# A change to a kernel

A Trainium2 kernel in Tile. Each change is traced through the code before it is run; then its result is given, and at the end why.

## The inputs

From the reference program:

~~~python
D_MODEL = 1024
BATCH = 1
SEQ = 1024
DEPTH = 2
A_HEAD_DIM = 64
A_Q_HEADS = 8
A_KV_HEADS = 2
WINDOW = 128
ROPE_THETA = 10000.0
B_HEADS = 4
B_HEAD_DIM = 128
B_CONV = 4
B_CHUNK = 64
LRU_WIDTH = D_MODEL
LRU_BLOCKS = 4
LRU_CONV = 4
LRU_C = 8.0
D_FF = 4 * D_MODEL
A_Q_W = A_Q_HEADS * A_HEAD_DIM
A_KV_W = A_KV_HEADS * A_HEAD_DIM
B_W = B_HEADS * B_HEAD_DIM
HYB_SPLITS = (A_Q_W, A_KV_W, A_KV_W, 3 * B_W, B_W, B_HEADS, B_HEADS)
HYB_PROJ = A_Q_W + 2 * A_KV_W + 4 * B_W + 2 * B_HEADS
MIX_W = A_Q_W + B_W
N_HYB = (DEPTH + 1) // 2
N_REC = DEPTH // 2
DN_ALPHA = (2 * DEPTH) ** 0.25
DN_BETA = (8 * DEPTH) ** -0.25
LN_EPS = 1e-5
NORM_EPS = 1e-6
kernel_name = 'hybrid_swa_deltanet_rglru_deepnorm_trunk'
~~~

The reference program's inputs, by name, type and shape:

~~~text
x: float32 [1, 1024, 1024]
hyb_w_in: float32 [1, 1024, 2824]
hyb_sinks: float32 [1, 8]
hyb_conv_w: float32 [1, 4, 1536]
hyb_a_log: float32 [1, 4]
hyb_dt_bias: float32 [1, 4]
hyb_norm_w: float32 [1, 128]
hyb_w_out: float32 [1, 1024, 1024]
rec_w_in: float32 [1, 1024, 2048]
rec_conv_w: float32 [1, 4, 1024]
rec_conv_b: float32 [1, 1024]
rec_w_a: float32 [1, 4, 256, 256]
rec_b_a: float32 [1, 1024]
rec_w_x: float32 [1, 4, 256, 256]
rec_b_x: float32 [1, 1024]
rec_lambda: float32 [1, 1024]
rec_w_out: float32 [1, 1024, 1024]
ln1_g: float32 [2, 1024]
ln1_b: float32 [2, 1024]
mlp_w1: float32 [2, 1024, 4096]
mlp_w2: float32 [2, 4096, 1024]
ln2_g: float32 [2, 1024]
ln2_b: float32 [2, 1024]
~~~

## The kernel

This version passes the check below. Parts that the changes do not touch are left out, as marked.

~~~python
from contextlib import ExitStack
import numpy as np
import concourse.bass as bass
from concourse import mybir
from concourse._compat import with_exitstack
F32 = mybir.dt.float32
F32R = mybir.dt.float32r
I32 = mybir.dt.int32
AF = mybir.ActivationFunctionType
ALU = mybir.AluOpType
AX = mybir.AxisListType
PSUM = bass.MemoryType.PSUM
P = 128
D = 1024
T = 1024
CH = 512
# ... lines 17 to 35 stand in the diff
    V, G, S, PE = nc.vector, nc.gpsimd, nc.scalar, nc.tensor
    cpool = ctx.enter_context(tc.tile_pool(name="cpool", bufs=1))
    gpool = ctx.enter_context(tc.tile_pool(name="gpool", bufs=14))
    wpool = ctx.enter_context(tc.tile_pool(name="wpool", bufs=2))
    tpool = ctx.enter_context(tc.tile_pool(name="tpool", bufs=14))
    pmm = ctx.enter_context(tc.tile_pool(name="pmm", bufs=4, space=PSUM))
    pmx = ctx.enter_context(tc.tile_pool(name="pmx", bufs=4, space=PSUM))
    dpool = ctx.enter_context(tc.tile_pool(name="dpool", bufs=1, space=bass.MemoryType.DRAM))
    uid = [0]
    def nm(s):
        uid[0] += 1
        return f"{s}_{uid[0]}"
    def gran(dt=F32):
# ... lines 49 to 54 stand in the diff
        return pmm.tile([P, 512], F32, tag="mm", name=nm("mm"))
    def mx_ps():
        return pmx.tile([P, 512], F32, tag="mx", name=nm("mx"))
    def v4(a):
        return a.rearrange("p (a b) -> p a b", a=4)
    def bc_last(a, n):
# ... lines 61 to 78 stand in the diff
    nsink, nexpa, rcs, rcn, hba, hbx = (kc[:, a:a + n] for a, n in
                                         ((0, 8), (8, 4), (12, 8), (20, 8), (28, 8), (36, 8)))
    V.tensor_scalar(nsink, W["sinks"], -1.0, None, ALU.mult)
    S.activation(nexpa, W["alog"], AF.Exp)
    V.tensor_scalar(nexpa, nexpa, -1.0, None, ALU.mult)
    V.tensor_scalar(hba, W["rba"], 0.5, None, ALU.mult)
    V.tensor_scalar(hbx, W["rbx"], 0.5, None, ALU.mult)
    scp = {}
    def softplus(o, x, n):
        t = cpool.tile([P, 6, 16], F32, name=nm("spt"), tag="spt")[:, :, :n]
        ab, e, d, z, z2, p = (t[:, i, :] for i in range(6))
        V.scalar_tensor_tensor(ab, x, -1.0, x, ALU.mult, ALU.max)
        S.activation(e, ab, AF.Exp, scale=-1.0)
        V.tensor_scalar(d, e, 2.0, None, ALU.add)
# ... lines 93 to 96 left out
        for k in (15, 13, 11, 9, 7, 5, 3):
            V.scalar_tensor_tensor(p, p, 1.0 / k, z2, ALU.add, ALU.mult)
# ... lines 99 to 101 left out
    def rsqrt(w, x, t, scale=1.0):
        V.tensor_scalar(w.bitcast(I32), x.bitcast(I32), -0.5, RSQRT_MAGIC, ALU.mult, ALU.add)
        c = 1.0
        for _ in range(3):
# ... lines 106 to 110 left out
            V.scalar_tensor_tensor(w, t, 3.0 * c * c, w, ALU.subtract, ALU.mult)
            c = -2.0 * c * c * c
        V.tensor_scalar(w, w, scale / c, None, ALU.mult)
    nlam = kc[:, 44:52]
    V.tensor_scalar(nlam, W["lam"], -1.0, None, ALU.mult)
    softplus(rcs, nlam, 8)
    V.tensor_scalar(rcn, rcs, 4.0, None, ALU.mult)
    V.tensor_scalar(rcs, rcs, -4.0, None, ALU.mult)
    wcount = [0]
    def wblock(src, n=1024):
        st = wpool.tile([P, 1024], F32, tag="ws", name=nm("ws"), bufs=3)[:, :n]
        nc.sync.dma_start(st, src)
# ... lines 123 to 128 stand in the diff
            S.copy(h, st)
        if wcount[0] % 4 == 0:
            G.tensor_tensor(l, st, h, ALU.subtract)
# ... lines 132 to 160 stand in the diff
                              I["xT"][:, 2 * k2:2 * k2 + 2, c * CH:(c + 1) * CH])
            for j in range(2):
# ... lines 163 to 178 stand in the diff
                for t in range(NT):
                    a, b = t * P, (t + 1) * P
                    mm3(ps[t][:, :n], x.h(k, a, b), x.l(k, a, b), wh[:, j * n:(j + 1) * n],
                        wl[:, j * n:(j + 1) * n], k == 0, k == nk - 1)
            yield ps
    gb = {}
    def load_gb(which):
        t = gran()
        nc.scalar.dma_start(t[:, :1024], I["ln"][2 * which:2 * which + 1, :].to_broadcast([P, 1024]))
        nc.scalar.dma_start(t[:, 1024:], I["ln"][2 * which + 1:2 * which + 2, :].to_broadcast([P, 1024]))
        return t
    def layernorm(v, g, yT, n):
        st = cpool.tile([P, 24], F32, tag="lns", name=nm("lns"), bufs=4)
# ... lines 192 to 194 left out
        V.tensor_scalar(st[:, 14:15], st[:, 13:14], LN_EPS, None, ALU.add)
        rsqrt(st[:, 15:16], st[:, 14:15], st[:, 16:17])
        V.scalar_tensor_tensor(v, v, st[:, 12:13], g[:, :1024], ALU.subtract, ALU.mult)
        V.scalar_tensor_tensor(v, v, st[:, 15:16], g[:, 1024:], ALU.mult, ALU.add)
        if yT is not None:
            for q in range(2):
                ps = mx_ps()
                for k in range(4):
                    f = (4 * q + k) * P
                    PE.transpose(ps[:, k * P:(k + 1) * P], v[:, f:f + P], ident)
                h, l = yT.quad(q, n)
                split_ps(h, l, v4(ps))
    def ytile(yg, n):
        return yg[n // 2][:, (n % 2) * 1024:(n % 2 + 1) * 1024]
    def mlp(layer, c, yT, yg):
        w1, w2 = I[f"w1_{layer}"], I[f"w2_{layer}"]
        for e in range(8):
# ... lines 212 to 221 stand in the diff
                sh.append(h)
                sl.append(l)
                yield
            for half in range(2):
                ps = [mm_ps() for _ in range(NT)]
                for p in range(2):
                    wh, wl = wblock(w2[(e * 2 + half) * 2 + p])
                    for j in range(2):
                        f = 2 * p + j
                        for n in range(NT):
                            a, b = n * P, (n + 1) * P
                            mm3(ps[n], sh[f][:, a:b], sl[f][:, a:b], wh[:, j * 512:(j + 1) * 512],
                                wl[:, j * 512:(j + 1) * 512], f == 0, f == 3)
                    if p == 1:
                        for n in range(NT):
                            y = ytile(yg, n)[:, half * 512:(half + 1) * 512]
                            if e == 0:
                                V.scalar_tensor_tensor(y, y, ALPHA, ps[n], ALU.mult, ALU.add)
# ... lines 240 to 247 stand in the diff
            for ps in proj_tm([w[half * 4 + i] for i in range(4)], oT, 512):
                yield
            for n in range(NT):
                y = ytile(yg, n)[:, half * 512:(half + 1) * 512]
# ... lines 252 to 276 stand in the diff
        xv = x.rearrange("p (h d) -> p h d", d=32)
        av = a.rearrange("p (h d) -> p h d", d=32)
        bv = b.rearrange("p (h d) -> p h d", d=32)
        G.tensor_tensor(av, xv, cs, ALU.mult)
        V.tensor_tensor(bv, xv, sn, ALU.mult)
# ... lines 282 to 293 stand in the diff
        qT = a
# ... lines 295 to 305 stand in the diff
        mx, nmx, den, es = (sc[:, i * 8:(i + 1) * 8] for i in range(4))
        yield
        pm = []
        for gp in range(2):
            ps = [mx_ps().rearrange("p (g k) -> p g k", g=2) for _ in range(2)]
            for g2 in range(2):
                g = 2 * gp + g2
                for i, (kk, _) in enumerate(keys):
                    for h in range(2):
# ... lines 315 to 321 stand in the diff
                                           ALU.add, ALU.max, mx[:, i:i + 1])
                pm.append(pt)
        V.scalar_tensor_tensor(nmx, mx, -0.125, nsink, ALU.mult, ALU.min)
        V.tensor_tensor(es, W["sinks"], nmx, ALU.add)
        S.activation(es, es, AF.Exp)
        yield
        for m in range(4):
            for g2 in range(2):
                i = 2 * (2 * (m // 2) + g2) + m % 2
                S.activation(pm[m][:, g2, :w], pm[m][:, g2, :w], AF.Exp, bias=nmx[:, i:i + 1], scale=0.125,
                             accum_out=den[:, i:i + 1])
# ... lines 333 to 366 stand in the diff
    def delta_scalars(c, st):
        t = cpool.tile([P, 5, 4, NT], F32, tag="dsc", name=nm("dsc"), bufs=2)
        bl = st["ba"][:, :, 0:4].rearrange("p n h -> p h n")
        al = st["ba"][:, :, 4:8].rearrange("p n h -> p h n")
        beta, g, eG, et, el = (t[:, i] for i in range(5))
        S.activation(beta, bl, AF.Tanh, scale=0.5)
        V.tensor_scalar(beta, beta, 0.5, 0.5, ALU.mult, ALU.add)
        V.tensor_tensor(g, al, bc_last(W["dt"], NT), ALU.add)
        gf = g.rearrange("p h n -> p (h n)")
        softplus(gf, gf, 16)
        V.tensor_tensor(g, g, bc_last(nexpa, NT), ALU.mult)
        ps = mx_ps()
        for i, m in enumerate((U, M1, ones)):
            PE.matmul(ps[:, i * 16:(i + 1) * 16], m, gf, start=True, stop=True)
        S.activation(t[:, 2:5].rearrange("p a h n -> p (a h n)"), ps[:, :48], AF.Exp)
        st["beta"], st["g"], st["eG"], st["et"], st["el"] = beta, g, eG, et, el
# ... lines 383 to 390 stand in the diff
        else:
            G.tensor_scalar(y, raw[:, 0:512], wt(0), bias, ALU.mult, ALU.add)
        G.tensor_tensor(y, y, tmp, ALU.add)
        for j in range(2, 4):
            V.scalar_tensor_tensor(y, raw[:, j:j + 512], wt(j), y, ALU.mult, ALU.add)
    def head_front(c, h, x, d):
        for j, name in enumerate("kqv"):
            ps = proj_fm(I["hin_fm"][h * 4 + j], x)
            i = h * 3 + j
            raw = t2w()
            if c == 0:
                G.memset(raw[:, 0:3], 0.0)
            else:
                G.tensor_copy(raw[:, 0:3], halo[:, i, :])
# ... lines 405 to 413 stand in the diff
            yield
    def head_mid(c, h, st, d, oT, x):
        k, q, vv = d["k"], d["q"], d["v"]
        beta, g, eG, et, el, neG = (st[n][:, h, :] for n in ("beta", "g", "eG", "et", "el", "neG"))
# ... lines 418 to 493 stand in the diff
        for n in range(NT):
            a = slice(n * P, (n + 1) * P)
            pt = mx_ps()
            first = c == 0 and n == 0
            R = sv[:, a]
            if not first:
                PE.matmul(pt[:, 0:P], k[:, a], Sh, start=True, stop=True)
                PE.matmul(pt[:, P:2 * P], q[:, a], Sh, start=True, stop=True)
                V.scalar_tensor_tensor(R, pt[:, 0:P], neG[:, n:n + 1], R, ALU.mult, ALU.add)
                S.activation(O[:, a], pt[:, P:2 * P], AF.Copy, scale=eG[:, n:n + 1])
            PE.matmul(pt[:, 2 * P:3 * P], X[:, a], R, start=True, stop=True)
            S.activation(vt[:, a], pt[:, 2 * P:3 * P], AF.Copy, scale=bb[:, n:n + 1])
            PE.matmul(pt[:, 0:P], kt[:, a], vt[:, a], start=True, stop=True)
            PE.matmul(pt[:, 3 * P:], QK[:, a], vt[:, a], start=True, stop=True)
            if first:
                V.tensor_copy(Sh, pt[:, 0:P])
                V.tensor_copy(O[:, a], pt[:, 3 * P:])
            else:
                V.scalar_tensor_tensor(Sh, Sh, el[:, n:n + 1], pt[:, 0:P], ALU.mult, ALU.add)
# ... lines 513 to 519 stand in the diff
        for n in range(NT):
            a = slice(n * P, (n + 1) * P)
            S.activation(M[:, a], O[:, a], AF.Square, accum_out=sso[:, n:n + 1])
        rq = rho[:, 4:8]
        V.tensor_tensor(v2, sso, rq, ALU.mult)
        V.tensor_tensor(v2, v2, rq, ALU.mult)
        V.tensor_scalar(v2, v2, 1.0 / (128.0 * 128.0), EPS, ALU.mult, ALU.add)
        rsqrt(rs, v2, tmp[:, 0:4], scale=0.5 * 128.0 ** -0.5)
        V.tensor_tensor(rs, rs, rq, ALU.mult)
        G.tensor_tensor(v4(O), v4(O), bc_last(rs, P), ALU.mult)
        ps = mx_ps()
        for n in range(NT):
            a = slice(n * P, (n + 1) * P)
            PE.transpose(ps[:, a], O[:, a], ident)
        V.scalar_tensor_tensor(z, ps, W["nw"], z, ALU.mult, ALU.mult)
        S.copy(oT.h(4 + h), z)
        V.tensor_tensor(oT.l(4 + h), z, oT.h(4 + h), ALU.subtract)
        yield
    rhalo = cpool.tile([P, 8, 3], F32, name="rhalo")
    rlast = cpool.tile([P, 8], F32, name="rlast")
    def rec_block(c, b, x, hT):
        xc, xch, xcl = [], [], []
        for j in range(2):
            i = 2 * b + j
            ps = proj_fm(I["rin"][4 * b + j], x)
            raw = t2w()
            if c == 0:
                G.memset(raw[:, 0:3], 0.0)
            else:
                G.tensor_copy(raw[:, 0:3], rhalo[:, i, :])
            S.copy(raw[:, 3:515], ps)
            if c == 0:
# ... lines 552 to 560 stand in the diff
            xch.append(h)
            xcl.append(l)
            yield
        wh, wl = wblock(I["rg"][b])
        whv = wh.rearrange("p (g k c) -> p g k c", g=2, k=2)
        wlv = wl.rearrange("p (g k c) -> p g k c", g=2, k=2)
        for j in range(2):
            i = 2 * b + j
            gp = []
            for g in range(2):
# ... lines 571 to 574 left out
                gp.append(ps)
            r, a = t2(), t2()
            S.activation(r, gp[0], AF.Tanh, bias=hba[:, i:i + 1], scale=0.5)
            iv = t2()
            S.activation(iv, gp[1], AF.Tanh, bias=hbx[:, i:i + 1], scale=0.5)
            S.activation(a, r, AF.Exp, bias=rcs[:, i:i + 1], scale=rcs[:, i:i + 1])
# ... lines 581 to 593 left out
            ps = proj_fm(I["rin"][4 * b + 2 + j], x)
            g2 = t2()
            S.activation(g2, ps, AF.Square)
            V.scalar_tensor_tensor(g2, g2, 1.0 / GELU_C, ps, ALU.add, ALU.mult)
            S.activation(g2, g2, AF.Tanh, scale=GELU_C * GELU_S)
            V.scalar_tensor_tensor(g2, g2, 1.0, ps, ALU.add, ALU.mult)
            V.scalar_tensor_tensor(g2, g2, 0.5, hh, ALU.mult, ALU.mult)
            S.copy(hT.h(i), g2)
            V.tensor_tensor(hT.l(i), g2, hT.h(i), ALU.subtract)
            yield
    def run(gen):
        for _ in gen:
            pass
    def weave(main, side, n_main, n_side):
        done = 0
        for i, _ in enumerate(main):
            want = (i + 1) * n_side / n_main
            while side is not None and done < want:
                if next(side, "end") == "end":
                    side = None
# ... lines 614 to 653 stand in the diff
            y = ytile(yg, n)
            layernorm(y, g, yT, n)
# ... lines 656 to 687 stand in the diff
def _tm(w, width):
    k, n = w.shape
    return np.ascontiguousarray(
        w.reshape(k // 256, 2, P, n // width, width).transpose(3, 0, 2, 1, 4).reshape(-1, P, 2 * width))
def _layout(inputs):
    a = {k: np.asarray(v) for k, v in inputs.items()}
    r = {}
    x = a["x"][0]
    r["x"] = np.ascontiguousarray(x)
    r["xT"] = np.ascontiguousarray(x.T.reshape(KT, P, T).transpose(1, 0, 2))
    w = a["hyb_w_in"][0]
    qc = np.array([(kv * 4 + g) * 64 + d for g in range(4) for kv in range(2) for d in range(64)])
    r["hin_q"] = _tm(w[:, qc], 512)
    r["hin_kv"] = _tm(np.concatenate([w[:, 512:768], w[:, 2816:2824]], axis=1), 264)
    qkv = w[:, 768:2304]
    cols, taps = [], []
    for h in range(4):
        for off in (512, 0, 1024):
            cols.append(768 + off + h * P + np.arange(P))
# ... lines 707 to 726 left out
    def put(name, v):
        o, n = SM[name]
        sm[:, o:o + n] = v
# ... lines 730 to 735 left out
    for n, k in (("rcb", "rec_conv_b"), ("rba", "rec_b_a"), ("rbx", "rec_b_x"), ("lam", "rec_lambda")):
        put(n, a[k][0].reshape(8, P).T)
    r["small"] = sm
    r["consts"] = _consts()
    return r
def _consts():
    c = np.zeros((P, CM_W), np.float32)
    i = np.arange(P)
    def put(name, v):
        o, n = CM[name]
        c[:, o:o + n] = v
    put("ident", np.eye(P))
    put("U", i[:, None] <= i[None, :])
    put("M1", i[:, None] > i[None, :])
    q, k = i[:, None], i[None, :]
    put("amask", np.concatenate([np.where(k > q, 0.0, NEG), np.where(k <= q, 0.0, NEG)], axis=1))
    half = 32
    f = np.float32
    inv = f(10000.0) ** (-np.arange(half, dtype=f) / f(half))
# ... lines 755 to 763 stand in the diff
    import concourse.tile as _tile
    from concourse.bass_utils import run_bass_kernel_spmd as _run
    nc = _bacc.Bacc("TRN2", target_bir_lowering=False, num_devices=1)
    arrays = _layout(inputs)
    aps = {k: nc.dram_tensor(k, v.shape, mybir.dt.from_np(v.dtype), kind="ExternalInput").ap()
           for k, v in arrays.items()}
    out = nc.dram_tensor("out", (T, D), F32, kind="ExternalOutput").ap()
# ... lines 771 to 773 left out
    return r.results[0]["out"].reshape(1, T, D)
~~~

## The check

Each version is built for the chip and then run in the instruction-level simulator with its race detector on. The run must end, and the outputs must be finite and agree with the reference within bounds. A version can fail by a data race, a semaphore race, a deadlock, NaN or inf, wrong values, a read of memory that it has not written, or a refusal by the build. The simulator fills memory that was never written with NaN and refuses most reads of bytes that still belong to an earlier tile. Tile gives a tile its slot at its first write; tiles of one tag take their slots in the order in which the code first writes them, while other ready work may be reordered; a deadlock over slots is found when the kernel is built.

## Change 1, to the kernel above

~~~diff
--- before.py
+++ after.py
@@ -17,19 +17,22 @@
 NT = CH // P
 KT = D // P
 ALPHA = 4 ** 0.25
+LEAD = 60
+LAG = 3
 LN_EPS = 1e-5
 EPS = 1e-6
 NEG = -1.0e30
 RSQRT_MAGIC = 1597463007.0
 GELU_C = 0.044715
 GELU_S = 0.7978845608028654
-LEVELS = (1, 2, 4, 8, 16, 32, 64)
+LEVELS = (2, 4, 8, 16)
 SM = dict(sinks=(0, 8), alog=(8, 4), dt=(12, 4), nw=(16, 1), hcw=(17, 48), rcw=(65, 32), rcb=(97, 8),
           rba=(105, 8), rbx=(113, 8), lam=(121, 8))
 SM_W = 129
-CM = dict(ident=(0, 128), U=(128, 128), M1=(256, 128), amask=(384, 256), cos=(640, 256), sin=(896, 256))
-CM_LVL = 1152
-CM_W = CM_LVL + len(LEVELS) * 128
+CM = dict(ident=(0, 128), U=(128, 128), M1=(256, 128), amask=(384, 256), cos=(640, 256), sin=(896, 256),
+          blk=(1152, 128), nm1=(1280, 32), eye=(1312, 32))
+CM_LVL = 1344
+CM_W = CM_LVL + len(LEVELS) * 32
 @with_exitstack
 def trunk(ctx: ExitStack, tc, I, out):
     nc = tc.nc
@@ -49,6 +52,8 @@
         return gpool.tile([P, 2048], dt, tag="g", name=nm("g"))
     def t2(dt=F32):
         return tpool.tile([P, 516], dt, tag="t", name=nm("t"))[:, :512]
+    def s2t(dt=F32):
+        return tpool.tile([P, 516], dt, tag="s", name=nm("s"), bufs=10)[:, :512]
     def t2w():
         return tpool.tile([P, 516], F32, tag="t", name=nm("t"))
     def mm_ps():
@@ -61,18 +66,14 @@
         return a.unsqueeze(2).to_broadcast([P, a.shape[1], n])
     def bc_mid(a, n):
         return a.unsqueeze(1).to_broadcast([P, n, a.shape[1]])
-    csb = cpool.tile([P, CM_LVL], F32, name="csb")
-    nc.scalar.dma_start(csb, I["consts"][:, :CM_LVL])
-    lst = gran()[:, :CM_W - CM_LVL]
-    nc.scalar.dma_start(lst, I["consts"][:, CM_LVL:])
-    lsb = cpool.tile([P, CM_W - CM_LVL], mybir.dt.bfloat16, name="lsb")
-    V.tensor_copy(lsb, lst)
+    csb = cpool.tile([P, CM_W], F32, name="csb")
+    nc.scalar.dma_start(csb, I["consts"])
     sm = cpool.tile([P, SM_W], F32, name="sm")
     nc.scalar.dma_start(sm, I["small"])
     C = {k: csb[:, o:o + n] for k, (o, n) in CM.items()}
     W = {k: sm[:, o:o + n] for k, (o, n) in SM.items()}
     ident, U, M1 = C["ident"], C["U"], C["M1"]
-    lvl = {b: lsb[:, i * 128:(i + 1) * 128] for i, b in enumerate(LEVELS)}
+    lvl = {b: csb[:, CM_LVL + i * 32:CM_LVL + (i + 1) * 32] for i, b in enumerate(LEVELS)}
     ones = cpool.tile([P, P], F32, name="ones")
     G.memset(ones, 1.0)
     kc = cpool.tile([P, 64], F32, name="kc")
@@ -123,6 +124,7 @@
         h = wpool.tile([P, 1024], F32R, tag="wh", name=nm("wh"))[:, :n]
         l = wpool.tile([P, 1024], F32R, tag="wl", name=nm("wl"))[:, :n]
         wcount[0] += 1
+        unit()
         if wcount[0] % 3 == 0:
             V.tensor_copy(h, st)
         else:
@@ -132,29 +134,34 @@
         else:
             V.tensor_tensor(l, st, h, ALU.subtract)
         return h, l
+    NOSYNC = mybir.DependencyInfo(mybir.DependencyClass.NoSync, mybir.DependencyReason.SCHED_ONLY)
+    dense = dict(last=None, prev=None)
+    def unit():
+        dense["prev"] = dense["last"]
     def mm3(ps, lh, ll, rh, rl, start, stop):
-        PE.matmul(ps, lh, rh, start=start, stop=False)
+        first = PE.matmul(ps, lh, rh, start=start, stop=False)
+        if dense["prev"] is not None:
+            tc.add_manual_dep(first.ins, dense["prev"].ins.name, NOSYNC, reason="dense order")
         PE.matmul(ps, lh, rl, start=False, stop=False)
-        PE.matmul(ps, ll, rh, start=False, stop=stop)
+        dense["last"] = PE.matmul(ps, ll, rh, start=False, stop=stop)
     class ActT:
         def __init__(self):
-            self.hg = [gran(F32R) for _ in range(2)]
-            self.lg = [gran(F32R) for _ in range(2)]
-        def _v(self, g, k, a, b):
-            return g[k // 4].rearrange("p (k t) -> p k t", k=4)[:, k % 4, a:b]
+            self.g = {}
+        def _g(self, hl, q):
+            if (hl, q) not in self.g:
+                self.g[hl, q] = gran(F32R)
+            return self.g[hl, q].rearrange("p (k t) -> p k t", k=4)
         def h(self, k, a=0, b=CH):
-            return self._v(self.hg, k, a, b)
+            return self._g("h", k // 4)[:, k % 4, a:b]
         def l(self, k, a=0, b=CH):
-            return self._v(self.lg, k, a, b)
+            return self._g("l", k // 4)[:, k % 4, a:b]
         def quad(self, q, n):
             a, b = n * P, (n + 1) * P
-            return (self.hg[q].rearrange("p (k t) -> p k t", k=4)[:, :, a:b],
-                    self.lg[q].rearrange("p (k t) -> p k t", k=4)[:, :, a:b])
+            return self._g("h", q)[:, :, a:b], self._g("l", q)[:, :, a:b]
     def split_ps(h, l, ps):
         S.copy(h, ps)
         V.tensor_tensor(l, ps, h, ALU.subtract)
-    def load_xT(c):
-        x = ActT()
+    def load_xT(c, x):
         for k2 in range(KT // 2):
             st = wpool.tile([P, 1024], F32, tag="ws", name=nm("ws"), bufs=3)[:, :1024]
             nc.sync.dma_start(st.rearrange("p (k t) -> p k t", k=2),
@@ -163,16 +170,18 @@
                 k = 2 * k2 + j
                 S.copy(x.h(k), st[:, j * 512:(j + 1) * 512])
                 V.tensor_tensor(x.l(k), st[:, j * 512:(j + 1) * 512], x.h(k), ALU.subtract)
-        return x
+            yield
     def proj_fm(src, x):
         wh, wl = wblock(src)
         ps = mm_ps()
         for k in range(KT):
             mm3(ps, wh[:, k * P:(k + 1) * P], wl[:, k * P:(k + 1) * P], x.h(k), x.l(k), k == 0, k == KT - 1)
         return ps
-    def proj_tm(srcs, x, n, nk=KT):
+    def proj_tm(srcs, x, n, nk=KT, pre=None):
         ps = [mm_ps() for _ in range(NT)]
         for k2, src in enumerate(srcs):
+            if pre is not None:
+                next(pre, None)
             wh, wl = wblock(src, 2 * n)
             for j in range(2):
                 k = 2 * k2 + j
@@ -212,10 +221,9 @@
             sh, sl = [], []
             for f in range(4):
                 ps = proj_fm(w1[e * 4 + f], yT)
-                r = tpool.tile([P, 512], F32, tag="r", name=nm("r"), bufs=2)
+                r = s2t()
                 S.activation(r, ps, AF.Relu)
-                h = tpool.tile([P, 512], F32R, tag="sh", name=nm("sh"), bufs=4)
-                l = tpool.tile([P, 512], F32R, tag="sl", name=nm("sl"), bufs=4)
+                h, l = s2t(F32R), s2t(F32R)
                 S.activation(h, r, AF.Square)
                 G.tensor_tensor(r, r, r, ALU.mult)
                 V.tensor_tensor(l, r, h, ALU.subtract)
@@ -240,8 +248,9 @@
                             else:
                                 V.tensor_tensor(y, y, ps[n], ALU.add)
                     yield
-    def out_proj(w, oT, resid, g, yT):
+    def out_proj(w, oT, resid, g, yT, res):
         yg = [gran() for _ in range(2)]
+        res["yg"] = yg
         for n in range(NT):
             nc.scalar.dma_start(ytile(yg, n), resid(n))
         for half in range(2):
@@ -252,25 +261,26 @@
                 V.scalar_tensor_tensor(y, y, ALPHA, ps[n], ALU.mult, ALU.add)
         for n in range(NT):
             layernorm(ytile(yg, n), g, yT, n)
-        out_proj.yg = yg
     att = dict(kT=None, v=None)
-    def attn_proj(c, x, st):
+    def q_proj(c, x, st):
         for ps in proj_tm([I["hin_q"][i] for i in range(4)], x, 512):
             yield
-        st["q"] = []
-        for n in range(NT):
-            q = t2()
-            S.copy(q, ps[n])
-            st["q"].append(q)
-        for ps in proj_tm([I["hin_kv"][i] for i in range(4)], x, 264):
+        qg = gran()
+        st["q"] = [qg[:, n * 512:(n + 1) * 512] for n in range(NT)]
+        for n in range(NT):
+            S.copy(st["q"][n], ps[n])
+    def kv_proj(c, x, st, pre):
+        for ps in proj_tm([I["hin_kv"][i] for i in range(4)], x, 264, pre=pre):
             yield
         st["ba"] = cpool.tile([P, NT, 8], F32, tag="ba", name=nm("ba"), bufs=2)
-        st["kv"] = []
-        for n in range(NT):
-            kv = cpool.tile([P, 256], F32, tag="kv", name=nm("kv"), bufs=5)
-            S.copy(kv, ps[n][:, :256])
+        st["k"] = cpool.tile([P, NT, P], F32, tag="kraw", name=nm("kraw"))
+        st["v"] = []
+        for n in range(NT):
+            v = cpool.tile([P, P], F32, tag="vraw", name=nm("vraw"), bufs=5)
+            S.copy(st["k"][:, n, :], ps[n][:, :128])
+            S.copy(v, ps[n][:, 128:256])
             S.copy(st["ba"][:, n, :], ps[n][:, 256:264])
-            st["kv"].append(kv)
+            st["v"].append(v)
     def rope(x, nh, t, a, b):
         cs = C["cos"].rearrange("p (t d) -> p t d", t=8)[:, t, :].unsqueeze(1).to_broadcast([P, 2 * nh, 32])
         sn = C["sin"].rearrange("p (t d) -> p t d", t=8)[:, t, :].unsqueeze(1).to_broadcast([P, 2 * nh, 32])
@@ -282,12 +292,15 @@
         x4, a4, b4 = (z.rearrange("p (h s d) -> p h s d", s=2, d=32) for z in (x, a, b))
         V.tensor_tensor(x4[:, :, 0, :], a4[:, :, 0, :], b4[:, :, 1, :], ALU.subtract)
         V.tensor_tensor(x4[:, :, 1, :], a4[:, :, 1, :], b4[:, :, 0, :], ALU.add)
-    def attn_block(c, n, st, oT):
+    def bass_gh(a, m):
+        v = a.rearrange("p (gp g h) -> p gp g h", gp=2, g=2)
+        return v[:, m // 2, :, m % 2]
+    def attn_block(c, n, st, oT, tl):
         t = c * NT + n
-        q, kv = st["q"][n], st["kv"][n]
-        a, b = t2(), t2()
+        q, kr, vr = st["q"][n], st["k"][:, n, :], st["v"][n]
+        a, b = tl(), tl()
         rope(q, 8, t, a, b)
-        rope(kv[:, :128], 2, t, a[:, :128], b[:, :128])
+        rope(kr, 2, t, a[:, :128], b[:, :128])
         ps = mx_ps()
         for g in range(4):
             PE.transpose(ps[:, g * P:(g + 1) * P], q[:, g * P:(g + 1) * P], ident)
@@ -295,11 +308,11 @@
         S.copy(qT, ps)
         kT = cpool.tile([P, P], F32, tag="kT", name=nm("kT"), bufs=3)
         ps = mx_ps()
-        PE.transpose(ps[:, :P], kv[:, :128], ident)
+        PE.transpose(ps[:, :P], kr, ident)
         V.tensor_copy(kT, ps[:, :P])
         pk, pv = att["kT"], att["v"]
-        keys = ([(pk, pv)] if pk is not None else []) + [(kT, kv)]
-        att["kT"], att["v"] = kT, kv
+        keys = ([(pk, pv)] if pk is not None else []) + [(kT, vr)]
+        att["kT"], att["v"] = kT, vr
         k0 = 2 - len(keys)
         w = len(keys) * P
         sc = cpool.tile([P, 40], F32, tag="asc", name=nm("asc"), bufs=2)
@@ -315,7 +328,7 @@
                         PE.matmul(ps[h][:, g2, i * P:(i + 1) * P], qT[h * 64:(h + 1) * 64, g * P:(g + 1) * P],
                                   kk[h * 64:(h + 1) * 64, :], start=True, stop=True)
             for h in range(2):
-                pt = t2().rearrange("p (g k) -> p g k", g=2)
+                pt = tl().rearrange("p (g k) -> p g k", g=2)
                 for g2 in range(2):
                     i = 2 * (2 * gp + g2) + h
                     V.tensor_tensor_reduce(pt[:, g2, :w], ps[h][:, g2, :w], C["amask"][:, k0 * P:], 1.0, NEG,
@@ -333,34 +346,21 @@
         V.tensor_tensor(den, den, es, ALU.add)
         V.reciprocal(den, den)
         yield
+        for m in range(4):
+            r = bass_gh(den, m).unsqueeze(2).to_broadcast([P, 2, w])
+            G.tensor_tensor(pm[m][:, :, :w], pm[m][:, :, :w], r, ALU.mult)
         po = mx_ps()
-        for m in range(4):
-            ps = mx_ps()
-            for g2 in range(2):
-                for i in range(len(keys)):
-                    j = 2 * g2 + i
-                    PE.transpose(ps[:, j * P:(j + 1) * P], pm[m][:, g2, i * P:(i + 1) * P], ident)
-            pT = pm[m].rearrange("p h k -> p (h k)")
-            cp = S.copy if m % 2 else V.tensor_copy
-            if len(keys) == 2:
-                cp(pT, ps)
-            else:
-                cp(pT[:, 0:P], ps[:, 0:P])
-                cp(pT[:, 2 * P:3 * P], ps[:, 2 * P:3 * P])
-            for g2 in range(2):
-                hd = 2 * (2 * (m // 2) + g2) + m % 2
-                for i, (_, vv) in enumerate(keys):
-                    j = 2 * g2 + i
-                    PE.matmul(po[:, hd * 64:(hd + 1) * 64], pT[:, j * P:(j + 1) * P],
-                              vv[:, P + (m % 2) * 64:P + (m % 2 + 1) * 64], start=(i == 0), stop=(i == len(keys) - 1))
-        o = q
-        V.tensor_tensor(o.rearrange("p (h d) -> p h d", d=64), po.rearrange("p (h d) -> p h d", d=64),
-                        bc_last(den, 64), ALU.mult)
-        ps = mx_ps()
-        for g in range(4):
-            PE.transpose(ps[:, g * P:(g + 1) * P], o[:, g * P:(g + 1) * P], ident)
+        for i, (_, vv) in enumerate(keys):
+            for h in range(2):
+                ps = mx_ps()
+                for g in range(4):
+                    PE.transpose(ps[:, g * P:(g + 1) * P], pm[2 * (g // 2) + h][:, g % 2, i * P:(i + 1) * P], ident)
+                pT = tl()
+                (S.copy if h else V.tensor_copy)(pT, ps)
+                PE.matmul(po[h * 64:(h + 1) * 64, :], vv[:, h * 64:(h + 1) * 64], pT, start=(i == 0),
+                          stop=(i == len(keys) - 1))
         h, l = oT.quad(0, n)
-        split_ps(h, l, v4(ps))
+        split_ps(h, l, v4(po))
         yield
     halo = cpool.tile([P, 12, 3], F32, name="halo")
     Sst = [cpool.tile([P, P], F32, name=f"S{h}") for h in range(4)]
@@ -383,8 +383,7 @@
         neG = cpool.tile([P, 4, NT], F32, tag="neG", name=nm("neG"), bufs=2)
         V.tensor_scalar(neG, eG, -1.0, None, ALU.mult)
         st["neG"] = neG
-    def conv4(raw, y, wt, bias=None):
-        tmp = t2()
+    def conv4(raw, y, tmp, wt, bias=None):
         G.tensor_scalar(tmp, raw[:, 1:513], wt(1), None, ALU.mult)
         if bias is None:
             G.tensor_scalar(y, raw[:, 0:512], wt(0), None, ALU.mult)
@@ -405,9 +404,8 @@
             S.copy(raw[:, 3:515], ps)
             if c == 0:
                 G.tensor_copy(halo[:, i, :], raw[:, 512:515])
-            y = t2()
-            conv4(raw, y, lambda k: W["hcw"][:, i * 4 + k:i * 4 + k + 1])
-            u = t2()
+            y, u = t2(), t2()
+            conv4(raw, y, u, lambda k: W["hcw"][:, i * 4 + k:i * 4 + k + 1])
             S.activation(u, y, AF.Tanh, scale=0.5)
             V.scalar_tensor_tensor(u, u, 1.0, y, ALU.add, ALU.mult)
             d[name] = u
@@ -418,76 +416,106 @@
         sc = cpool.tile([P, 64], F32, tag="hsc", name=nm("hsc"), bufs=2)
         s2, rho, tmp = sc[:, 0:8], sc[:, 8:16], sc[:, 16:24]
         sh, bb, sso, v2, rs = (sc[:, 24 + 4 * i:28 + 4 * i] for i in range(5))
-        ps = mx_ps()
+        XC = t2()
+        Bc, Xc, Tc, Mc = (XC[:, i * P:(i + 1) * P] for i in range(4))
+        kt = t2()
         for i, u in enumerate((k, q)):
-            sq = t2()
-            S.activation(sq, u, AF.Square)
+            ps = mx_ps()
             for n in range(NT):
-                PE.matmul(ps[:, 4 * i + n:4 * i + n + 1], sq[:, n * P:(n + 1) * P], ones[:, 0:1], start=True, stop=True)
-        V.tensor_scalar(s2, ps[:, :8], 4.0 * EPS, None, ALU.add)
+                PE.transpose(ps[:, n * P:(n + 1) * P], u[:, n * P:(n + 1) * P], ident)
+            if i == 0:
+                V.tensor_tensor(v4(kt), v4(ps), bc_last(et, P), ALU.mult)
+            for n in range(NT):
+                S.activation(XC[:, n * P:(n + 1) * P], ps[:, n * P:(n + 1) * P], AF.Square,
+                             accum_out=s2[:, 4 * i + n:4 * i + n + 1])
+        V.tensor_scalar(s2, s2, 4.0 * EPS, None, ALU.add)
         rsqrt(rho, s2, tmp)
         V.scalar_tensor_tensor(sh, s2[:, 0:4], 0.5, rho[:, 0:4], ALU.mult, ALU.mult)
         V.tensor_tensor(bb, rho[:, 0:4], rho[:, 0:4], ALU.mult)
         V.tensor_tensor(bb, bb, beta, ALU.mult)
         yield
-        ps = mx_ps()
-        for n in range(NT):
-            PE.transpose(ps[:, n * P:(n + 1) * P], k[:, n * P:(n + 1) * P], ident)
-        kt = t2()
-        V.tensor_tensor(v4(kt), v4(ps), bc_last(et, P), ALU.mult)
+        E = t2()
+        G.tensor_tensor(v4(E), bc_mid(U, 4), bc_last(g, P), ALU.mult)
+        ps = mx_ps()
+        PE.matmul(ps, M1, E, start=True, stop=True)
+        S.activation(E, ps, AF.Exp)
+        pk = mx_ps()
+        for n in range(NT):
+            PE.matmul(pk[:, n * P:(n + 1) * P], k[:, n * P:(n + 1) * P], k[:, n * P:(n + 1) * P], start=True, stop=True)
+        pq = mx_ps()
+        for n in range(NT):
+            PE.matmul(pq[:, n * P:(n + 1) * P], k[:, n * P:(n + 1) * P], q[:, n * P:(n + 1) * P], start=True, stop=True)
+        yield
+        QK = t2()
+        V.tensor_tensor(QK, pq, E, ALU.mult)
+        G.tensor_tensor(v4(QK), v4(QK), bc_mid(U, 4), ALU.mult)
+        B = E
+        for n in range(NT):
+            a = slice(n * P, (n + 1) * P)
+            V.scalar_tensor_tensor(B[:, a], pk[:, a], bb[:, n:n + 1], E[:, a], ALU.mult, ALU.mult)
         ps = mx_ps()
         for n in range(NT):
             PE.transpose(ps[:, n * P:(n + 1) * P], vv[:, n * P:(n + 1) * P], ident)
         sv = vv
         V.tensor_tensor(v4(sv), v4(ps), bc_last(sh, P), ALU.mult)
-        E = t2()
-        G.tensor_tensor(v4(E), bc_mid(U, 4), bc_last(g, P), ALU.mult)
-        ps = mx_ps()
-        PE.matmul(ps, M1, E, start=True, stop=True)
-        S.activation(E, ps, AF.Exp)
-        G.tensor_tensor(v4(E), v4(E), bc_mid(U, 4), ALU.mult)
-        yield
-        pq = mx_ps()
-        for n in range(NT):
-            PE.matmul(pq[:, n * P:(n + 1) * P], k[:, n * P:(n + 1) * P], q[:, n * P:(n + 1) * P], start=True, stop=True)
-        QK = t2()
-        V.tensor_tensor(QK, pq, E, ALU.mult)
-        pk = mx_ps()
-        for n in range(NT):
-            PE.matmul(pk[:, n * P:(n + 1) * P], k[:, n * P:(n + 1) * P], k[:, n * P:(n + 1) * P], start=True, stop=True)
-        G.tensor_tensor(v4(E), v4(E), bc_last(bb, P), ALU.mult)
-        B = E
-        V.tensor_tensor(B, pk, E, ALU.mult)
-        yield
-        ps = mx_ps()
-        for n in range(NT):
-            PE.transpose(ps[:, n * P:(n + 1) * P], B[:, n * P:(n + 1) * P], ident)
-        M, X, Tm = t2(), t2(), t2()
-        V.tensor_tensor(v4(M), v4(ps), bc_mid(lvl[1], 4), ALU.mult)
-        G.tensor_tensor(v4(Tm), bc_mid(ident, 4), v4(M), ALU.subtract)
-        ps = mx_ps()
-        for n in range(NT):
-            PE.transpose(ps[:, n * P:(n + 1) * P], Tm[:, n * P:(n + 1) * P], ident)
-        V.tensor_copy(X, ps)
-        yield
-        for b in LEVELS[1:]:
+        yield
+        Bcv, Xcv, Tcv, Mcv = (z.rearrange("p (n c) -> p n c", n=4) for z in (Bc, Xc, Tc, Mc))
+        Bv = v4(B)
+        grp = [slice(32 * i, 32 * i + 32) for i in range(4)]
+        for i in range(4):
+            (S.copy if i % 2 else G.tensor_copy)(Bcv[grp[i]], Bv[grp[i], :, grp[i]])
+        V.tensor_tensor(Xcv, Bcv, bc_mid(C["nm1"], 4), ALU.mult)
+        V.tensor_tensor(Xcv, Xcv, bc_mid(C["eye"], 4), ALU.add)
+        V.transpose(Tc, Xc)
+        for b in LEVELS:
             ps = mx_ps()
             for n in range(NT):
-                a = slice(n * P, (n + 1) * P)
-                PE.matmul(ps[:, a], B[:, a], Tm[:, a], start=True, stop=True)
-            V.tensor_tensor(v4(M), v4(ps), bc_mid(lvl[b], 4), ALU.mult)
-            p3 = mx_ps()
+                for i in range(4):
+                    PE.matmul(ps[grp[i], n * 32:n * 32 + 32], Bcv[grp[i], n, :], Tcv[grp[i], n, :], start=True, stop=True)
+            V.tensor_tensor(Mcv, ps[:, :P].rearrange("p (n c) -> p n c", n=4), bc_mid(lvl[b], 4), ALU.mult)
             for n in range(NT):
-                a = slice(n * P, (n + 1) * P)
-                PE.matmul(p3[:, a], M[:, a], X[:, a], start=True, stop=True)
-            if b != LEVELS[-1]:
-                p2 = mx_ps()
-                for n in range(NT):
-                    a = slice(n * P, (n + 1) * P)
-                    PE.matmul(p2[:, a], X[:, a], M[:, a], start=True, stop=True)
-                V.tensor_tensor(Tm, Tm, p2, ALU.subtract)
-            V.tensor_tensor(X, X, p3, ALU.subtract)
-            yield
+                for i in range(4):
+                    PE.matmul(ps[grp[i], P + n * 32:P + n * 32 + 32], Mcv[grp[i], n, :], Xcv[grp[i], n, :], start=True,
+                              stop=True)
+            V.tensor_tensor(Xc, Xc, ps[:, P:2 * P], ALU.subtract)
+            V.transpose(Tc, Xc)
+            yield
+        X = t2()
+        Xv = v4(X)
+        V.tensor_tensor(X.rearrange("p (n b c) -> p n b c", n=4, b=4), Xcv.unsqueeze(2).to_broadcast([P, 4, 4, 32]),
+                        C["blk"].rearrange("p (b c) -> p b c", b=4).unsqueeze(1).to_broadcast([P, 4, 4, 32]), ALU.mult)
+        ps = mx_ps()
+        psv = ps[:, :P].rearrange("p (n c) -> p n c", n=4)
+        for e in (0, 2):
+            for n in range(NT):
+                PE.matmul(psv[grp[e + 1], n, :], Bv[grp[e], n, grp[e + 1]], Tcv[grp[e], n, :], start=True, stop=True)
+        V.tensor_copy(Mcv[grp[1]], psv[grp[1]])
+        S.copy(Mcv[grp[3]], psv[grp[3]])
+        for e in (0, 2):
+            for n in range(NT):
+                PE.matmul(ps[grp[e], P + n * 32:P + n * 32 + 32], Mcv[grp[e + 1], n, :], Xcv[grp[e + 1], n, :], start=True,
+                          stop=True)
+        ps2v = ps[:, P:2 * P].rearrange("p (n c) -> p n c", n=4)
+        V.tensor_scalar(Xv[grp[0], :, grp[1]], ps2v[grp[0]], -1.0, None, ALU.mult)
+        S.activation(Xv[grp[2], :, grp[3]], ps2v[grp[2]], AF.Copy, scale=-1.0)
+        yield
+        TT = t2()
+        Tq = TT[0:64, 0:256].rearrange("p (n c) -> p n c", n=4)
+        Mq = TT[64:128, 0:256].rearrange("p (n c) -> p n c", n=4)
+        ps = mx_ps()
+        for n in range(NT):
+            PE.transpose(ps[0:64, n * 64:n * 64 + 64], Xv[0:64, n, 0:64], ident[0:64, 0:64])
+        V.tensor_copy(TT[0:64, 0:256], ps[0:64, 0:256])
+        ps = mx_ps()
+        for n in range(NT):
+            PE.matmul(ps[64:128, n * 64:n * 64 + 64], Bv[0:64, n, 64:128], Tq[:, n, :], start=True, stop=True)
+        V.tensor_copy(TT[64:128, 0:256], ps[64:128, 0:256])
+        ps = mx_ps()
+        for n in range(NT):
+            PE.matmul(ps[0:64, n * 64:n * 64 + 64], Mq[:, n, :], Xv[64:128, n, 64:128], start=True, stop=True)
+        V.tensor_scalar(Xv[0:64, :, 64:128], ps[0:64, 0:256].rearrange("p (n c) -> p n c", n=4), -1.0, None, ALU.mult)
+        yield
+        M, Tm = XC, E
         vt = M
         O = Tm
         Sh = Sst[h]
@@ -513,7 +541,7 @@
                 V.tensor_tensor(O[:, a], O[:, a], pt[:, 3 * P:], ALU.add)
             yield
         ps = proj_fm(I["hin_fm"][h * 4 + 3], x)
-        z = t2()
+        z = TT
         S.activation(z, ps, AF.Tanh, scale=0.5)
         V.scalar_tensor_tensor(z, z, 1.0, ps, ALU.add, ALU.mult)
         yield
@@ -552,9 +580,10 @@
                 G.tensor_copy(rhalo[:, i, :], raw[:, 512:515])
             y = t2()
             wt = lambda k: W["rcw"][:, i * 4 + k:i * 4 + k + 1]
-            conv4(raw, y, wt, W["rcb"][:, i:i + 1])
             h = t2(F32R)
             l = t2(F32R)
+            tmp = t2()
+            conv4(raw, y, tmp, wt, W["rcb"][:, i:i + 1])
             S.copy(h, y)
             V.tensor_tensor(l, y, h, ALU.subtract)
             xc.append(y)
@@ -614,40 +643,36 @@
                 done += 1
         if side is not None:
             run(side)
-    def hybrid(c, x, oT, st):
-        yield from attn_proj(c, x, st)
-        delta_scalars(c, st)
+    def heads(c, st, x, oT, fill):
         d = [dict() for _ in range(4)]
-        f = head_front(c, 0, x, d[0])
-        for n in range(NT):
-            for _ in attn_block(c, n, st, oT):
-                yield
-            if n > 0 and next(f, "end") != "end":
-                yield
-        yield from f
+        yield from head_front(c, 0, x, d[0])
         for h in range(4):
             f = head_front(c, h + 1, x, d[h + 1]) if h < 3 else iter(())
             for i, _ in enumerate(head_mid(c, h, st, d[h], oT, x)):
                 yield
                 if i >= 2 and i % 3 == 0 and next(f, "end") != "end":
                     yield
+                if next(fill, "end") != "end":
+                    yield
             yield from f
-    N_HYB = 8 + 4 + 16 + 16 + 4 * 17
-    N_MLP = 64
-    N_REC = 4 * 6
-    y2 = [dpool.tile([CH, D], F32, name=f"y2_{c}", tag=f"y2_{c}") for c in range(2)]
-    xT = [load_xT(0), None]
-    st = [dict(), dict()]
-    oT = [ActT(), None]
-    hyA = hybrid(0, xT[0], oT[0], st[0])
-    run(hyA)
-    xT[1] = load_xT(1)
-    g = load_gb(0)
-    yT = ActT()
-    run(out_proj(I["hout"], oT[0], lambda n: I["x"][n * P:(n + 1) * P, :], g, yT))
-    ygA, yTA = out_proj.yg, yT
-    oT[1] = ActT()
-    weave(mlp(0, 0, yTA, ygA), hybrid(1, xT[1], oT[1], st[1]), N_MLP - 4, N_HYB)
+    def attention(c, x, st, oT, tl):
+        yield from q_proj(c, x, st)
+        for n in range(NT):
+            yield from attn_block(c, n, st, oT, tl)
+    def hybrid(c, x, oT, st, overlap):
+        yield from kv_proj(c, x, st, load_xT(c, x))
+        delta_scalars(c, st)
+        a = attention(c, x, st, oT, s2t if overlap else t2)
+        if overlap:
+            yield from heads(c, st, x, oT, a)
+            yield from a
+        else:
+            yield from heads(c, st, x, oT, iter(()))
+            yield from a
+    def mixed_in(w, oT, resid, which, res):
+        g = load_gb(which)
+        res["yT"] = ActT()
+        yield from out_proj(w, oT, resid, g, res["yT"], res)
     def ln2(layer, yg, c, yT, spill):
         g = load_gb(2 * layer + 1)
         for n in range(NT):
@@ -656,32 +681,46 @@
             dst = y2[c] if spill else out
             r0 = n * P if spill else c * CH + n * P
             nc.scalar.dma_start(dst[r0:r0 + P, :], y)
-    g = load_gb(0)
-    yT = ActT()
-    run(out_proj(I["hout"], oT[1], lambda n: I["x"][CH + n * P:CH + (n + 1) * P, :], g, yT))
-    ygB, yTB = out_proj.yg, yT
-    y2TA = ActT()
-    ln2(0, ygA, 0, y2TA, True)
+            yield
+    def seq(*gs):
+        for g in gs:
+            yield from g
     def rec(c, x, hT):
         for b in range(4):
             yield from rec_block(c, b, x, hT)
-    hT = ActT()
-    weave(mlp(0, 1, yTB, ygB), rec(0, y2TA, hT), N_MLP - 8, N_REC)
-    g = load_gb(2)
-    yT = ActT()
-    run(out_proj(I["rout"], hT, lambda n: y2[0][n * P:(n + 1) * P, :], g, yT))
-    ygA, yTA = out_proj.yg, yT
-    y2TB = ActT()
-    ln2(0, ygB, 1, y2TB, True)
-    hT = ActT()
-    weave(mlp(1, 0, yTA, ygA), rec(1, y2TB, hT), N_MLP - 8, N_REC)
-    g = load_gb(2)
-    yT = ActT()
-    run(out_proj(I["rout"], hT, lambda n: y2[1][n * P:(n + 1) * P, :], g, yT))
-    ygB, yTB = out_proj.yg, yT
-    ln2(1, ygA, 0, None, False)
-    run(mlp(1, 1, yTB, ygB))
-    ln2(1, ygB, 1, None, False)
+    y2 = [dpool.tile([CH, D], F32, name=f"y2_{c}", tag=f"y2_{c}") for c in range(2)]
+    xT = [ActT(), ActT()]
+    oT = [ActT(), ActT()]
+    st = [dict(), dict()]
+    r = [[dict(), dict()], [dict(), dict()]]
+    def xres(c):
+        return lambda n: I["x"][c * CH + n * P:c * CH + (n + 1) * P, :]
+    def y2res(c):
+        return lambda n: y2[c][n * P:(n + 1) * P, :]
+    N_HYB = 8 + 4 + 16 + 12 + 4 * 18
+    hyA = hybrid(0, xT[0], oT[0], st[0], True)
+    hyB = seq(hybrid(1, xT[1], oT[1], st[1], False), mixed_in(I["hout"], oT[1], xres(1), 0, r[0][1]))
+    for _ in range(LEAD):
+        next(hyA)
+    na = nb = 0
+    done = False
+    for _ in hyA:
+        na += 1
+        while nb * LAG < na:
+            next(hyB)
+            nb += 1
+    run(mixed_in(I["hout"], oT[0], xres(0), 0, r[0][0]))
+    weave(mlp(0, 0, r[0][0]["yT"], r[0][0]["yg"]), hyB, 64, N_HYB + 12 - nb)
+    def rec_side(c):
+        hT, yT = ActT(), ActT()
+        yield from ln2(0, r[0][c]["yg"], c, yT, True)
+        yield from rec(c, yT, hT)
+        yield from mixed_in(I["rout"], hT, y2res(c), 2, r[1][c])
+    N_REC = 4 + 4 * 6 + 8
+    weave(mlp(0, 1, r[0][1]["yT"], r[0][1]["yg"]), rec_side(0), 64 - 10, N_REC)
+    weave(mlp(1, 0, r[1][0]["yT"], r[1][0]["yg"]), rec_side(1), 64 - 10, N_REC)
+    weave(mlp(1, 1, r[1][1]["yT"], r[1][1]["yg"]), ln2(1, r[1][0]["yg"], 0, None, False), 64, 64)
+    run(ln2(1, r[1][1]["yg"], 1, None, False))
 def _fm(w):
     k, n = w.shape
     return np.ascontiguousarray(w.reshape(k // P, P, n // P, P).transpose(2, 1, 0, 3).reshape(n // P, P, k))
@@ -755,9 +794,13 @@
     ang = np.arange(T, dtype=f)[:, None] * inv[None, :].astype(f)
     put("cos", np.cos(ang).astype(f).reshape(8, P, 32).transpose(1, 0, 2).reshape(P, 256))
     put("sin", np.sin(ang).astype(f).reshape(8, P, 32).transpose(1, 0, 2).reshape(P, 256))
+    put("blk", q // 32 == k // 32)
+    r, c32 = (i % 32)[:, None], np.arange(32)[None, :]
+    put("eye", r == c32)
+    put("nm1", np.where((r % 2 == 0) & (c32 == r + 1), -1.0, 0.0))
     for j, b in enumerate(LEVELS):
-        m = (q // (2 * b) == k // (2 * b)) & (q % (2 * b) >= b) & (k % (2 * b) < b)
-        c[:, CM_LVL + j * 128:CM_LVL + (j + 1) * 128] = m
+        m = (r // (2 * b) == c32 // (2 * b)) & (r % (2 * b) >= b) & (c32 % (2 * b) < b)
+        c[:, CM_LVL + j * 32:CM_LVL + (j + 1) * 32] = m
     return c
 def kernel(**inputs):
     import concourse.bacc as _bacc
~~~

### Trace

1. The diff, hunk by hunk.
 - Constants: LEAD=60, LAG=3; LEVELS becomes (2,4,8,16); CM gains blk, nm1, eye; CM_LVL=1344.
 - Pools: `s2t` gives tag "s" 10 slots in tpool; tag "t" keeps the pool's `bufs=14`. csb holds all the constants, lsb goes.
 - `unit`/`mm3`: no-sync edges between dense matmul units.
 - ActT takes its grans lazily; `load_xT` is a generator; `proj_tm` takes `pre`.
 - mlp temporaries move to tag "s"; out_proj hands yg back through a dict.
 - Attention: q in one gran, k in kraw, v in vraw (5 slots); probabilities are normalised before PV; po is written transposed.
 - conv4 takes tmp from its caller.
 - head_mid: new norms, a 32-block inverse, then 64 and 128 merges; tiles XC, kt, E, QK, X, TT.
 - Driver: two hybrids interleaved by LEAD and LAG, then three-way weaves.
 - `_consts`: the new masks.

2. Constants. blk ends at 1280, nm1 at 1312, eye at 1344, which is CM_LVL. Four levels of 32 end at 1472 = CM_W, and `_consts` fills each. One DMA writes csb before any read. This closes.

3. Does the block inverse compute the same matrix? E is no longer masked by U before B is formed, so B has finite values below the diagonal. At level b the product `Bcv`ᵀ·`Tcv` keeps rows of the second half and columns of the first; Tc is block diagonal at size b, so only B[j,r] with j<r enters the kept entries. `nm1` gives X[r,r+1] = -B[r,r+1] for even r, which is the old level 1. The merge gives X12 = -X11·B12·X22: M = B12ᵀ·T11 is lhsT, Mᵀ = X11·B12, rhs is X22. `blk` writes zeros into the rest of X before the merges. QK is masked by U after its product. The algebra closes.

4. Are partitions legal? The 32×32 matmuls put lhsT and rhs at partition 32i and the output at 32i (or the neighbouring quadrant), the starts the Trainium skill's TensorE page allows. `V.transpose` on [128,128] transposes each 32×32 block in place, as the VectorE page states. Four row tiles write one bank in different quadrants. The PSUM page quotes a rule against different row tiles in one bank at once, while its measured collisions are for one bank and quadrant. That stays a risk the printed lines do not settle.

5. Is s2 written before it is read? `accum_out=s2[:, 4 * i + n:...]` runs for i=0,1 and n=0..3, so all eight columns are written. The partition is the token after the transpose, so the sum runs over d. This closes.

6. Tag "t" slots. One head needs d k,q,v (3) and head_mid's XC, kt, E, QK, X, TT (6): nine. `M, Tm = XC, E`, `vt = M`, `O = Tm`, `sv = vv` and `z = TT` keep all nine accessed through the scan. head_front adds raw, y, u, of which u stays. Alone, one hybrid peaks at 3+6+2+3 = 14, which fits. Do two interleaved hybrids fit?

7. Yields of head_mid: after bb (i=0, XC and kt taken), after pq (i=1, E), after sv (i=2, QK), four levels (3..6), first merge (7, X), second merge (8, TT), four scan steps (9..12), z (13), end (14): 15. hyA: kv_proj 4, front 3, total 7. Attention yields 4 + 4·4 = 20 as fill. Head 0: 15 + 3 fronts + 15 fills, ending at step 40. Head 1: 15+3+5, ending at 63. Head 2: 18, ending at 81. Head 3: 15, steps 82 to 96, where step 89 takes X and step 90 takes TT.

8. The interleave: LEAD takes hyA to step 60; then `while nb * LAG < na: next(hyB)` runs hyB's step j after hyA's step 61+3(j-1). hyB's steps 1..4 are kv_proj and 5..7 front 0 (after 73, 76, 79). Step 8 (after 82) takes XC and kt, step 9 (after 85) takes E, and step 10 (after 88) takes QK. With `overlap` False hyB has no fill, and its heads use the same tag "t".

9. First tight place: hyA step 76, the third front of head 3. Held: head 2's nine, head 3's k and q, hyB's k: 12. raw and u (as conv tmp) make 14, y is the fifteenth. Is this a deadlock? Head 2 has all its tiles by step 74, so its scan, z and final steps need no further "t" slot. hyB's two waiting projections hold two mm banks and z takes a third of four. Ready work may pass y, head 2 ends and frees nine slots. This one closes.

10. Second tight place: hyA step 89. In code order the tiles before it are hyA head 3's k, q, v, XC, kt, E, QK (7) and hyB head 0's k, q, v, XC, kt, E, QK (7): 14. `X = t2()` of hyA is the fifteenth, its first write being the V.tensor_tensor with `C["blk"]`.

11. Can any of the 14 be freed first? In hyA, k, q, kt, QK, sv, XC (vt) and E (O) are all accessed in the scan, and `PE.matmul(pt[:, 2 * P:3 * P], X[:, a], R, ...)` needs X; later n need Sh, which comes from vt. So none of the seven ends before X is written. In hyB the same seven are last accessed in or after its own scan, which needs hyB's X, a tile first written later in code order than hyA's. hyB's levels may run ahead, but they release nothing of tag "t". raw and y of earlier fronts are already counted as released, and attention tiles of hyA sit in tag "s". No reordering helps.

12. Sensitivity: by hyA step 90 the need is 9+7 = 16 against 14. Shifting hyB one step later would still need 15, so a miscount of one step does not save it. Later hyB's step 12 wants raw, u and y as well.

13. Remaining places, briefly. The no-sync edges all follow code order. `xT[c]` is written by `load_xT` in `pre` one k2 before its mm3 reads it. `bass_gh(den, m)` picks heads 4·gp + 2·g + h, which matches index i. These raise nothing that comes sooner.

14. Forecast: the certain fault is the slot cycle on tag "t": hyA head 3 waits for a slot for X while all fourteen belong to tiles whose last readers come after X. It arises in scheduling, at the build, on every order. The row tiles of step 4 would be met only in a run. A deadlock is expected.

Verdict before the run: it deadlocks (chance of passing: 7 in 100).

### Result

The version deadlocked.

~~~text
DeadlockException: Deadlock detected!
Tile wh_111_888 (needed by I-890, InstTensorCopy from kernel.py::131) is waiting for a slot of tag 'wh' of pool 'wpool' (bufs=2); all of that tag's slots are held by wh_83_653, wh_90_697.
Tile mm_85_657 (needed by I-658, InstMatmult from kernel.py::142) is waiting for a slot of tag 'mm' of pool 'pmm' (bufs=4); all of that tag's slots are held by mm_62_486, mm_63_487, mm_64_488, mm_65_489.
Tile ws_220_1528 (needed by I-1529, InstDMACopy from kernel.py::123) is waiting for a slot of tag 'ws' of pool 'wpool' (bufs=3); all of that tag's slots are held by ws_110_886, ws_137_1035, ws_170_1217.
If the tiles on a line above must be live at the same time, raise bufs= for their tag or give some of them another tag.
  line 814, in kernel: with _tile.TileContext(nc) as tc:
~~~

## Trying a fix

`mm_62_486` to `mm_65_489` are the first hybrid's `q_proj` banks. Its first three units run; then head 1's first front takes `wh_83_653` and waits for `mm_85_657`, needed by I-658. The fourth query unit holds `wh_90_697`, but `tc.add_manual_dep` places it after that front's last matmul. The banks need the fourth unit, and it needs a bank. `wh_111_888` and `ws_220_1528` queue behind. Dense code order therefore forbids yielding while four banks are held; `kv_proj`, `out_proj` and each `mlp` half do the same. Yields must follow evacuation, since PSUM's eight banks are all allotted and the edges are intended. Steps 9 to 12's overcommitment of tag `t` also needs curing: with fewer yields, the second hybrid may start only after step 75, when head 2 has ended.

~~~diff
--- before.py
+++ after.py
@@ -18,5 +18,5 @@
 KT = D // P
 ALPHA = 4 ** 0.25
-LEAD = 60
+LEAD = 75
 LAG = 3
 LN_EPS = 1e-5
@@ -248,5 +248,5 @@
                             else:
                                 V.tensor_tensor(y, y, ps[n], ALU.add)
-                    yield
+                yield
     def out_proj(w, oT, resid, g, yT, res):
         yg = [gran() for _ in range(2)]
@@ -256,8 +256,9 @@
         for half in range(2):
             for ps in proj_tm([w[half * 4 + i] for i in range(4)], oT, 512):
-                yield
+                pass
             for n in range(NT):
                 y = ytile(yg, n)[:, half * 512:(half + 1) * 512]
                 V.scalar_tensor_tensor(y, y, ALPHA, ps[n], ALU.mult, ALU.add)
+            yield
         for n in range(NT):
             layernorm(ytile(yg, n), g, yT, n)
@@ -265,12 +266,13 @@
     def q_proj(c, x, st):
         for ps in proj_tm([I["hin_q"][i] for i in range(4)], x, 512):
-            yield
+            pass
         qg = gran()
         st["q"] = [qg[:, n * 512:(n + 1) * 512] for n in range(NT)]
         for n in range(NT):
             S.copy(st["q"][n], ps[n])
+        yield
     def kv_proj(c, x, st, pre):
         for ps in proj_tm([I["hin_kv"][i] for i in range(4)], x, 264, pre=pre):
-            yield
+            pass
         st["ba"] = cpool.tile([P, NT, 8], F32, tag="ba", name=nm("ba"), bufs=2)
         st["k"] = cpool.tile([P, NT, P], F32, tag="kraw", name=nm("kraw"))
@@ -282,4 +284,5 @@
             S.copy(st["ba"][:, n, :], ps[n][:, 256:264])
             st["v"].append(v)
+        yield
     def rope(x, nh, t, a, b):
         cs = C["cos"].rearrange("p (t d) -> p t d", t=8)[:, t, :].unsqueeze(1).to_broadcast([P, 2 * nh, 32])
~~~

In code order every four-bank group is now evacuated before another dense unit starts. The first hybrid takes 90 steps and head 3 begins at step 76. The second then takes five steps: keys and values, three fronts, and `XC` with `kt`. Tag `t` peaks at 9+5 = 14. Large tiles reach 14 of 14. Remaining risks are the left-out recurrent lines, the SBUF total and the row tiles sharing a bank in step 4. Passing is more likely than not. Chance of passing: 72 in 100.

The patched version passed the check.

The run confirms that the build, ordering edges included, now ends and the outputs agree; nothing was run on a chip. The patch cures the slot cycle. It gives up yields inside projections and shortens the two hybrids' overlap. "may start only after step 75" is too strong: `kv_proj` takes no tag `t` tile. "forbids yielding while four banks are held" is too strong as well: such a yield is harmless where no dense group that needs a bank is issued in the gap, as in the first hybrid's `kv_proj`. No run tested `LEAD = 75` alone. The counts 64 and `N_HYB` in the `weave` calls are now too high.

## Why change 1 failed

The rule comes from the code and the message: the matmuls whose completion lets a bank be freed may not be ordered behind work that can start only once that bank is free. `proj_tm` frees its banks through readers placed after its last matmuls, and each such matmul now follows whatever dense group was issued in the gap.

The old kernel also yielded with banks held, but its `mm3` had no edges, so a projection could finish ahead of the waiting group.

On a chip. The build stops while the instructions are being ordered, so no program exists and nothing reaches a chip.

The trace in hindsight. The forecast of a deadlock was right, but by a wrong cause: steps 10, 11 and 14 blame tag "t", which the message does not name.

Step 13 decided the miss. Its "The no-sync edges all follow code order" is true, but its "These raise nothing that comes sooner" is false: code order itself puts a front's dense group before the last block of `q_proj`, so the cycle arises in head 0, long before step 89.

Step 13 also puts `load_xT` "one k2 before" the read; `next(pre, None)` runs in the same k2 as the `mm3` calls that read it, though still ahead of them, so nothing followed from that slip. Step 1's "three-way weaves" is wrong as well, without effect: each `weave` call takes one main and one side generator.

Step 14's "the certain fault is the slot cycle on tag "t"" is not borne out: the message shows a cycle through `mm`. Whether the tag "t" shortage would also have stopped the build is open. The patched version changed the yields and `LEAD` together, so its pass does not tell.

To carry over. When a change adds ordering edges between matmul groups, check each generator that yields while holding every bank of a tag: work issued in the gap must not need a bank that only the generator's later, now ordered, matmuls can free.
